# A change to a kernel

A Trainium2 kernel in raw Bass. Each change is traced through the code before it is run; then its result is given, and at the end why.

## The inputs

From the reference program:

~~~python
D_MODEL = 1024
BATCH = 1
SEQ = 256
DEPTH = 1
DEC_BATCH = 8
DEC_SEQ = 4
PAST_LEN = 2048
PAGE_SIZE = 128
POOL_WINDOWS = (2, 4, 8, 16)
POOL_GROUPS = 4
POOL_GROUP_DIM = D_MODEL // 8
D_POOL = POOL_GROUPS * POOL_GROUP_DIM
POOL_BUF = 16 - 1
RET_HEADS = 4
RET_DK = D_MODEL // 8
RET_DV = D_MODEL // 4
D_RET_K = RET_HEADS * RET_DK
D_RET_V = RET_HEADS * RET_DV
RET_CHUNK = 128
ROPE_BASE = 10000.0
IN_WIDTHS = (D_POOL, D_RET_K, D_RET_K, D_RET_V, D_RET_V, D_MODEL, D_MODEL)
D_IN = D_POOL + 2 * D_RET_K + 2 * D_RET_V + 2 * D_MODEL
N_EXPERTS = 64
TOP_K = 8
N_GROUPS = 8
TOPK_GROUPS = 4
D_EXPERT = D_MODEL // 4
ROUTED_SCALE = 2.5
N_MOD = 6
EPS = 1e-6
kernel_name = "hybrid_pool_retention_moe_decode_step"
_drawn_inputs = setup_inputs
def setup_inputs(seed: int = 0) -> dict:
    key = jax.random.key(seed)
    ks = jax.random.split(key, 32)
    nrm = jax.random.normal
    f32 = jnp.float32
    inp = {
        "x_prompt": nrm(ks[0], (BATCH, SEQ, D_MODEL), f32),
        "x_sample": nrm(ks[1], (DEC_BATCH, DEC_SEQ, D_MODEL), f32),
        "c_prompt": nrm(ks[2], (BATCH, D_MODEL), f32),
        "c_sample": nrm(ks[3], (DEC_BATCH, D_MODEL), f32),
        "state_pool": nrm(ks[4], (DEPTH, DEC_BATCH, POOL_BUF, D_POOL), f32),
        "state_ret": 0.5 * nrm(ks[5], (DEPTH, DEC_BATCH, RET_HEADS, RET_DK, RET_DV), f32),
        "w_ada": 0.5 * D_MODEL ** -0.5 * nrm(ks[6], (DEPTH, D_MODEL, N_MOD * D_MODEL), f32),
        "b_ada": 0.01 * nrm(ks[7], (DEPTH, N_MOD * D_MODEL), f32),
        "g_norm1": 1.0 + 0.01 * nrm(ks[8], (DEPTH, D_MODEL), f32),
        "w_in": D_MODEL ** -0.5 * nrm(ks[9], (DEPTH, D_MODEL, D_IN), f32),
        "w_pool_group": POOL_GROUP_DIM ** -0.5 * nrm(ks[10], (DEPTH, POOL_GROUPS, POOL_GROUP_DIM, POOL_GROUP_DIM), f32),
        "pool_scale": 1.0 + 0.1 * nrm(ks[11], (DEPTH, D_POOL), f32),
        "w_branch_pool": D_POOL ** -0.5 * nrm(ks[12], (DEPTH, D_POOL, D_MODEL), f32),
        "w_branch_ret": D_RET_V ** -0.5 * nrm(ks[13], (DEPTH, D_RET_V, D_MODEL), f32),
        "w_out": D_MODEL ** -0.5 * nrm(ks[14], (DEPTH, D_MODEL, D_MODEL), f32),
        "g_norm2": 1.0 + 0.01 * nrm(ks[15], (DEPTH, D_MODEL), f32),
        "w_router": D_MODEL ** -0.5 * nrm(ks[16], (DEPTH, D_MODEL, N_EXPERTS), f32),
        "b_router": 0.01 * nrm(ks[17], (DEPTH, N_EXPERTS), f32),
        "w_exp_gate": D_MODEL ** -0.5 * nrm(ks[18], (DEPTH, N_EXPERTS, D_MODEL, D_EXPERT), f32),
        "w_exp_up": D_MODEL ** -0.5 * nrm(ks[19], (DEPTH, N_EXPERTS, D_MODEL, D_EXPERT), f32),
        "w_exp_down": D_EXPERT ** -0.5 * nrm(ks[20], (DEPTH, N_EXPERTS, D_EXPERT, D_MODEL), f32),
        "w_sh_gate": D_MODEL ** -0.5 * nrm(ks[21], (DEPTH, D_MODEL, D_EXPERT), f32),
        "w_sh_up": D_MODEL ** -0.5 * nrm(ks[22], (DEPTH, D_MODEL, D_EXPERT), f32),
        "w_sh_down": D_EXPERT ** -0.5 * nrm(ks[23], (DEPTH, D_EXPERT, D_MODEL), f32),
        "g_final": 1.0 + 0.01 * nrm(ks[24], (D_MODEL,), f32),
    }
    return inp
def setup_inputs(seed=0):
    import zlib
    import numpy as np
    out = dict(_drawn_inputs(seed))
    spreads = {}
    factors = {}
    for name, (base, spread) in spreads.items():
        noise = np.random.default_rng([zlib.crc32(name.encode()), seed]).standard_normal(out[name].shape)
        drawn = base * np.exp(spread * noise) if base else spread * noise
        out[name] = __import__('jax').numpy.asarray(drawn.astype(out[name].dtype))
    for name, factor in factors.items():
        out[name] = (out[name] * factor).astype(out[name].dtype)
    return out
~~~

## The kernel

This version passes the check below. Parts that the changes do not touch are left out, as marked.

~~~python
import itertools
from contextlib import ExitStack
import numpy as np
import concourse.bass as bass
from concourse import mybir
ALU = mybir.AluOpType
ACT = mybir.ActivationFunctionType
F32 = mybir.dt.float32
F32R = mybir.dt.float32r
I32 = mybir.dt.int32
AX_X = mybir.AxisListType.X
P = 128
D = 1024
KD = D // P
SEQ, DEC_B, DEC_L = 256, 8, 4
NS = DEC_B * DEC_L
T = SEQ + NS
# ... lines 18 to 21 left out
G = 4
# ... lines 23 to 30 left out
DE = 256
SCALE_OUT = 2.5
EPS = 1e-6
BC = 512
RING = 3
# ... lines 36 to 148 left out
def build(nc, consts, x_prompt, x_sample, c_prompt, c_sample, state_pool, state_ret, w_ada, b_ada, g_norm1,
          w_in, w_pool_group, pool_scale, w_branch_pool, w_branch_ret, w_out, g_norm2, w_router, b_router,
          w_exp_gate, w_exp_up, w_exp_down, w_sh_gate, w_sh_up, w_sh_down, g_final,
# ... lines 152 to 155 left out
    with ExitStack() as ctx:
        def sb(name, shape):
            return ctx.enter_context(nc.sbuf_tensor(name, shape, F32))
        def sb_r(name, shape):
            return ctx.enter_context(nc.sbuf_tensor(name, shape, F32R))
        def sem(name):
            return ctx.enter_context(nc.semaphore(name))
# ... lines 163 to 174 left out
        def mb(name, shape):
            return mixer.enter_context(nc.sbuf_tensor(name, shape, F32))
        ring = mb("ring", [P, RING, KD * BC])
        split = ExitStack()
        t_hi, t_lo = ([split.enter_context(nc.sbuf_tensor(f"t_{name}{j}", [P, KD, P], F32R)) for j in range(4)]
                      for name in ("hi", "lo"))
        x_hi = split.enter_context(nc.sbuf_tensor("x_hi", [P, KD, T], F32R))
        x_lo = split.enter_context(nc.sbuf_tensor("x_lo", [P, KD, T], F32R))
        split.close()
        S = mb("S", [P, G, DEC_B, DV])
# ... lines 185 to 195 left out
        def mr(name, shape, kind=F32R):
            return mixer_r.enter_context(nc.sbuf_tensor(name, shape, kind))
        ring_lo = mr("ring_lo", [P, RING, KD * BC])
        mr("under_S", [P, G, DEC_B, DV], F32)
        under_hi = mr("under_hi", [P, KD, T])
        merged_hi = mr("merged_hi", [P, KD, T])
        mr("under_scratch", [P, 5100 - 2 * KD * T], F32)
        w_hi = [mr(f"w_hi{j}", [P, KD, P]) for j in range(3)]
        mr("under_zT", [P, Z_G, T], F32)
        under_lo = mr("under_lo", [P, KD, T])
        merged_lo = mr("merged_lo", [P, KD, T])
        mixer_r.close()
        w_gu = [None] * 5
        w_dn = [None] * 5
        for j in (2, 3):
            w_gu[j] = sb(f"w_gu{j}", [P, 2, KD, DE])
        for j in (2, 3):
            w_dn[j] = sb(f"w_dn{j}", [P, 2, D])
        w_gu[0] = sb("w_gu0", [P, 2, KD, DE])
# ... lines 215 to 222 stand in the diff
        yl = sb_r("yl", [P, D])
        oh = sb_r("oh", [P, 3, 4 * C])
        sg = sb("sg", [P, DE])
        hid = sb("hid", [P, DE])
        hidT = sb("hidT", [P, 2, 2 * C])
        ohg = sb("ohg", [P, 3, P])
        after_shared = sb("after_shared", [P, 128])
        w_gu[1] = sb("w_gu1", [P, 2, KD, DE])
        xh = sb_r("xh", [P, 2, D])
        xl = sb_r("xl", [P, 2, D])
        xs = sb_r("xs", [P, D])
        pt = [sb_r(f"pt{j}", [P, T]) for j in range(2)]
        gslot = [sb(f"gslot{j}", [P, 1]) for j in range(2)]
        keyc = sb("keyc", [P, 3, NCH])
        gatec = sb("gatec", [P, 3, NCH])
        ids = ctx.enter_context(nc.sbuf_tensor("ids", [1, NCH], I32))
        nquads = ctx.enter_context(nc.sbuf_tensor("nquads", [1, 2], I32))
        routing = ExitStack()
        def rb(name, shape):
            return routing.enter_context(nc.sbuf_tensor(name, shape, F32))
# ... lines 243 to 252 left out
        w_gu[4] = sb("w_gu4", [P, 2, KD, DE])
# ... lines 254 to 276 left out
        arow_b = hflat[:, 1792:1792 + BC]
# ... lines 278 to 293 left out
        bank = [ctx.enter_context(nc.psum_tensor(f"bank{i}", [P, 512], F32)) for i in range(8)]
        ready = [sem(f"ready{i}") for i in range(8)]
        free = [sem(f"free{i}") for i in range(8)]
# ... lines 297 to 328 left out
        mready = [sem(f"mready{i}") for i in range(8)]
        mfree = [sem(f"mfree{i}") for i in range(8)]
# ... lines 331 to 341 left out
        M = Fills()
# ... lines 343 to 362 left out
        for half in range(2):
            x_a += ring_of_six(4)
            x_ss += [ring_of_six(4) for h in range(2)]
        x_r = ring_of_six(KD)
# ... lines 367 to 374 left out
        m_sgu = M.take(2)
# ... lines 376 to 378 left out
        m_sgu.append(M.take())
# ... lines 380 to 382 left out
        m_sgu.append(M.take())
# ... lines 384 to 386 left out
        m_sd = M.take(KD)
# ... lines 388 to 441 left out
        before = list(M.count)
# ... lines 443 to 451 left out
        m_el = [M.on(B_RING[k % 2]) for k in range(KD)]
        m_nf = M.on(B_GU)
        m_cols = M.on(B_GU)
        m_y = [M.on(b) for b in (*B_RING[2:], B_T, B_C)]
        def at(q, step, base):
            return base if q is None else q * step + base
        def tiles_of(turn, s):
            return [(turn.slots[s][e], 32 * u) for e, u in
                    ((e, u) for u, e in enumerate(e for e, ns in UNIT[turn.kinds[s]] for _ in range(ns // 32)))]
        def later(f, q):
            return f[1] if q is None else q * per[f[0]] + f[1]
        def m_fill_wait(pe, f, q=None):
            if f[1] > 0:
                pe.wait_ge(mfree[f[0]], later(f, q))
        def m_read_wait(eng, f, q=None):
            eng.wait_ge(mready[f[0]], later((f[0], f[1] + 1), q))
        def m_drain_wait(eng, f, q=None):
            eng.wait_ge(mfree[f[0]], later((f[0], f[1] + 1), q))
# ... lines 470 to 475 stand in the diff
        for name in ("eps", "ada_used", "xT_sq", "h1", "rot", "qd_s", "pm", "kbl", "osq", "qblk",
                     "gated", "merged", "x1_p", "xg_p", "xg_s", "x1_sq", "acc_s", "stack", "ls_s", "lr_s", "l0_s", "lt_s", "logit",
                     "rstd_s", "h2_m", "h2_p", "h2_s", "scored", "cleared", "router_set", "x1_whole", "x2_part", "x2_done", "x2_sq", "x2_sum", "yT", "col_s", "gates_s", "yh_s", "sg_s", "xh_s", "y_act", "y_dve",
                     "tile_hi", "tile_lo", "x_hi", "x_lo", "mix_hi", "mix_lo", "under_hi", "under_lo", "merged_hi", "merged_lo",
                     "sel_s", "no_s", "chunks_s", "tables_s", "oh_s", "ohg_s", "zero_s"):
            S_[name] = sem(name)
        dve_chain = sem("dve_chain")
        N_ADA_A, N_UQK, N_V, N_FM, N_ADA_B = 4, 3, 2, 6, 8
        n_v = N_ADA_A
        n_uqk = n_v + N_V
        n_fm = n_uqk + N_UQK
        n_mix = n_fm + N_FM
        n_ada = [n_mix + j for j in (0, 1, 2, 3, 5, 6, 8, 9)]
        n_bp = n_mix + 4
        n_br = [n_mix + 7, n_mix + 10]
        n_wo = [n_mix + 11, n_mix + 12]
        x_last = {n_bp: x_a[-1], n_br[0]: x_r[3], n_br[1]: x_r[7], n_wo[0]: x_m[3], n_wo[1]: x_m[7],
                  n_ada[3]: x_ada[0], n_ada[7]: x_ada[1]}
# ... lines 494 to 496 left out
        TILES_PER_TURN = 4 * RING
        def raw_tile(t):
            return wblk(N_ADA_A + t // 4)[:, :, t % 4 * P:(t % 4 + 1) * P]
        def slot(n):
            return n % RING
        def wblk(n):
            return ring[:, slot(n), :].rearrange("p (k c) -> p k c", k=KD)
        def arrived(pe, n, more=0):
            if n == n_v:
                pe.wait_ge(first_in[0], 16)
            else:
                pe.wait_ge(ring_in[slot(n)], 16 * (n // RING + (n < n_v or slot(n) != slot(n_v))) + more)
        def mix_tile(t):
            n = n_br[t // 4] if t < 8 else n_wo[t // 4 - 2]
            return wblk(n)[:, :, t % 4 * P:(t % 4 + 1) * P]
        def mix_tile_lo(t):
            n = n_br[t // 4] if t < 8 else n_wo[t // 4 - 2]
            return ring_lo[:, slot(n), :].rearrange("p (k c) -> p k c", k=KD)[:, :, t % 4 * P:(t % 4 + 1) * P]
        def slabs(n):
            return ring[:, slot(n), :].rearrange("p (k c) -> p k c", k=2)
        def ada_slabs(g, j):
            return wada.rearrange("(k p) c -> p k c", p=P)[:, 2 * j:2 * j + 2, bass.ds(AC * g, AC)]
        def cols(w, c0):
            return w.rearrange("(k p) c -> p k c", p=P)[:, :, bass.ds(c0, BC)]
# ... lines 521 to 527 stand in the diff
            return ap.rearrange("p (k q) -> p k q", k=KD)[:, :, 64 * c:64 * c + 64]
        rat = [0]
        def part(n):
            rat[0] += n
            return rwork[:, rat[0] - n:rat[0]]
        def by_token(n):
            return part(3 * n).rearrange("p (t e) -> p t e", t=3)
        sc_s, sc_b, sc_m, sc_r, gates, sel, keys = (by_token(E) for _ in range(7))
        gtop = part(3 * NG * 8).rearrange("p (t g e) -> p t g e", t=3, g=NG)
        gsc, grep = by_token(12), by_token(12)
        gsort, gmask, gfill, etop = (by_token(8) for _ in range(4))
        wsum, winv, cols_rstd = part(3), part(3), part(3)
        e_no, e_ob, e_key, e_rank, e_cap, e_cnt, e_more = (ework[:, j:j + 1] for j in range(7))
        e_full = ework[:, 8:12]
        q_full, q_n = ework[0:1, 12:26], ework[0:1, 26:27]
        oE = ework[:, 192:192 + OVER]
        e_keys, e_above = ework[:, 64:128], ework[:, 128:192]
        def table(at_, n):
            return ctab[:, at_ - C_TIE:at_ - C_TIE + n]
        N_FRONT_STORES = 1 + 2 + 1 + G
        block = ctx.enter_context(nc.Block())
# ... lines 549 to 552 left out
        def _(sp):
# ... lines 554 to 561 left out
            def used(n):
                if n == N_ADA_A - 1:
                    read_wait(sp, 0, z_ara[0])
                if n in x_last:
                    m_read_wait(sp, x_last[n])
                if n in ada_count:
                    sp.wait_ge(S_["ada_used"], ada_count[n])
                if N_ADA_A <= n < n_mix:
                    sp.wait_ge(S_["tile_lo"], 4 * (n - N_ADA_A + 1))
            def stream(n, src):
                if n >= RING:
                    used(n - RING)
                sp.dma_start(slabs(n) if n < N_ADA_A or n in n_ada else wblk(n), src)\
                  .then_inc(ring_in[slot(n)], 16)
            def load_gate_up(dst, wg, wu, arrive):
                sp.dma_start(dst[:, 0, :, :], wg).then_inc(arrive, 16)
                sp.dma_start(dst[:, 1, :, :], wu).then_inc(arrive, 16)
# ... lines 579 to 582 left out
            for j in range(N_ADA_A):
                stream(j, ada_slabs(0, j))
            used(n_v - RING)
            for c in range(2):
                cc = slice(c * BC // 2, (c + 1) * BC // 2)
                sp.dma_start(wblk(n_v)[:, :, cc], cols(win, BC * N_UQK)[:, :, cc]).then_inc(first_in[c], 16)
            for j in range(1, N_V):
                stream(n_v + j, cols(win, BC * (N_UQK + j)))
            sp.dma_start(cst[:, C_COS:NC_COLS], consts[:, C_COS:NC_COLS]).then_inc(ld["consts"], 16)
            sp.dma_start(prow, state_pool[0].rearrange("b r c -> (b r) c")).then_inc(ld["pool"], 16)
            for j in range(N_UQK):
                stream(n_uqk + j, cols(win, BC * j))
# ... lines 595 to 597 left out
            for j in range(N_FM):
                stream(n_fm + j, cols(win, BC * (N_UQK + N_V + j)))
            sp.dma_start(new_pool_sample[0, :, 0:PB - DEC_L, :], state_pool[0, :, DEC_L:PB, :]).then_inc(stored, 16)
            def ada_stream(j):
                stream(n_ada[j], ada_slabs(1 + j // 4, j % 4))
            ada_stream(0)
            ada_stream(1)
            read_wait(sp, 0, z_fm[-1])
            sp.wait_ge(S_["tile_lo"], N_TILES)
            for h in range(G):
                sp.dma_start(S[:, h, :, :], state_ret[0, :, h].rearrange("b d e -> d b e")).then_inc(ld["state"], 16)
            ada_stream(2)
            ada_stream(3)
            used(n_bp - RING)
            sp.dma_start(ring[:, slot(n_bp), :].rearrange("p (k c) -> p k c", k=G),
                         w_branch_pool[0].rearrange("(k p) c -> p k c", p=P)).then_inc(ring_in[slot(n_bp)], 16)
            for n in z_tail:
                drain_wait(sp, 0, n)
            sp.dma_start(new_pool_prompt[0, 0], ptail[0:PB, 0, :]).then_inc(stored, 16)
            sp.dma_start(new_pool_sample[0, :, PB - DEC_L:PB, :],
# ... lines 618 to 624 stand in the diff
            ada_stream(7)
            for h in range(2):
                m_read_wait(sp, x_r[2 * h + 1])
                sp.dma_start(wblk(n_br[1])[:, :, h * BC // 2:(h + 1) * BC // 2],
                             cols(w_branch_ret[0], BC)[:, :, h * BC // 2:(h + 1) * BC // 2]).then_inc(br_in[h], 16)
            for j in range(2):
                stream(n_wo[j], cols(w_out[0], BC * j))
            for h in range(G):
# ... lines 633 to 649 stand in the diff
                sp.dma_start(w_dn[j][:, :, :], routed(j)[2]).then_inc(dn_in[j], 16)
            def expert(entry):
                return routed(sp.value_load(ids[0:1, bass.ds(entry, 1)], min_val=0, max_val=E - 1))
            def load_down(j, wd):
                sp.dma_start(w_dn[j][:, :, :], wd).then_inc(dn_in[j], 16)
            sp.wait_ge(S_["chunks_s"], 2)
            m_drain_wait(sp, m_gatec)
            m_read_wait(sp, m_sd[-1])
            def gate_up(e, j):
                load_gate_up(w_gu[j], *e[0:2], gu_in[j])
            def next_turn(turn, experts, q=None):
                for s, js in enumerate((MLL, (2, 3))):
                    m_read_wait(sp, turn.g[s], q)
                    for j in js:
                        gate_up(experts[j], j)
                    m_read_wait(sp, turn.c[s][1], q)
                    for j in js:
                        load_down(j, experts[j][2])
            def five(entry):
# ... lines 669 to 701 left out
            for c in range(2):
                sp.wait_ge(S_["y_act"], c + 1)
                sp.wait_ge(S_["y_dve"], c + 1)
                cc = slice(c * BC, (c + 1) * BC)
                sp.dma_start(yp[:, :, cc], ystage[:, 0:2, cc]).then_inc(stored, 16)
            sp.wait_ge(S_["y_act"], 3)
            ys = y_sample.rearrange("b l d -> (b l) d")
            for c in range(2):
                sp.dma_start(ys[:, c * BC:(c + 1) * BC], ystage[c * NS:(c + 1) * NS, 2, 0:BC]).then_inc(stored, 16)
            sp.wait_ge(stored, 16 * (N_FRONT_STORES + 4))
        @block.tensor
        def _(pe):
# ... lines 714 to 724 left out
            def ada(n0, z, y, between=None):
# ... lines 726 to 731 left out
                for g in range(len(z)):
                    fill_wait(pe, 0, z[g])
                    for j in range(4):
                        n = n0 + 4 * g + j
                        arrived(pe, n)
                        for kk in range(2):
                            k = 2 * j + kk
                            for c in range(4):
                                last = pe.matmul(out(0, z[g])[c * CQ:(c + 1) * CQ, :], cT[:, k, :],
                                                 slabs(n)[:, kk, c * BC:(c + 1) * BC], start=(k == 0), stop=(k == KD - 1))
# ... lines 742 to 826 left out
            def filled(ins, n):
                ins.then_inc(mready[n[0]], 1)
            def mout(n):
                return bank[n[0]]
            def slab(j):
                g, n = j // 4, n_ada[j]
                if j % 4 == 0:
                    m_fill_wait(pe, x_ada[g])
                arrived(pe, n)
                for kk in range(2):
                    k = 2 * (j % 4) + kk
                    for c in range(4):
                        last = pe.matmul(mout(x_ada[g])[c * CQ:(c + 1) * CQ, :], cT[:, k, :],
                                         slabs(n)[:, kk, c * BC:(c + 1) * BC], start=(k == 0), stop=(k == KD - 1))
                if j % 4 < 3:
                    last.then_inc(S_["ada_used"], 1)
                else:
                    filled(last, x_ada[g])
# ... lines 845 to 879 left out
            for h in range(G + 1):
                if h < G:
                    n = x_sc[h]
                    m_fill_wait(pe, n)
                    for t in range(2):
                        tt = slice(t * P, (t + 1) * P)
# ... lines 886 to 907 left out
                if h == 2 or h == G:
                    slab(h // 2 - 1)
# ... lines 910 to 922 left out
            slab(2)
# ... lines 924 to 933 left out
            slab(3)
# ... lines 935 to 938 left out
                    last = pe.matmul(mout(x_hn[h])[:, 0:T], ones, squares[:, G * et + h, :], start=(et == 0), stop=(et == 1))
                filled(last, x_hn[h])
            turn_rows(0)
            def state_update(h):
                for n in x_ss[h]:
                    m_fill_wait(pe, n)
                for j in range(2):
                    for r in range(4):
                        rows = slice(r * NS, (r + 1) * NS)
                        last = pe.matmul(mout(x_ss[h][r])[:, j * DV:(j + 1) * DV], kblk[rows, j, h * P:(h + 1) * P],
                                         v[rows, 2, h * DV:(h + 1) * DV], start=True, stop=True)
                        if j == 1:
                            filled(last, x_ss[h][r])
            arrived(pe, n_bp)
            for n in x_pg:
                m_drain_wait(pe, n)
            wbp = ring[:, slot(n_bp), :].rearrange("p (k c) -> p k c", k=G)
            pe.wait_ge(S_["kbl"], 1)
# ... lines 957 to 965 stand in the diff
            for k in range(KD):
                last = pe.matmul(mout(x_ls)[0:NSEQ, 0:E], modT[:, 3 * KD + k, :], wrt[:, k, :],
                                 start=(k == 0), stop=(k == KD - 1))
            filled(last, x_ls)
            for j in range(2):
                for t in range(4 * j, 4 * j + 4):
                    in_halves(x_r[t], t, under_hi, under_lo, "under_lo", 2)
                if j == 0:
                    pe.wait_ge(S_["stack"], 3)
                    m_drain_wait(pe, x_ls)
                    m_fill_wait(pe, x_lr)
                    for t, (t0, w) in enumerate(TOK):
                        hot = seq_hot[0][:, t0:t0 + w] if t < 2 else seq_hot[1]
                        last = pe.matmul(mout(x_lr)[0:w, t * E:(t + 1) * E], hot, shift_rows, start=True, stop=True)
                    filled(last, x_lr)
                    slab(6)
                    slab(7)
            turn_rows(1)
# ... lines 984 to 995 left out
                if f in (3, 5, 7):
                    router_pair(f - 3)
            m_fill_wait(pe, x_n2)
            pe.wait_ge(S_["acc_s"], KD - 2)
            pe.matmul(mout(x_n2)[:, 0:T], ones, sq_sum, start=True, stop=False)
            pe.wait_ge(S_["x1_sq"], KD)
            filled(pe.matmul(mout(x_n2)[:, 0:T], ones, zT[:, KD - 1, :], start=False, stop=True), x_n2)
            router_pair(KD - 2)
            m_fill_wait(pe, x_lt)
            m_drain_wait(pe, x_l0)
            for t, (t0, w) in enumerate(TOK):
                pe.matmul(mout(x_lt)[0:w, t * E:(t + 1) * E], halves[:, t0:t0 + w], stack, start=True, stop=True)
            m_drain_wait(pe, x_n2)
            for t, (t0, w) in enumerate(TOK):
                last = pe.matmul(mout(x_lt)[0:w, 3 * E + t:3 * E + t + 1], rstd[0:1, t0:t0 + w], ones[0:1, 0:1],
                                 start=True, stop=True)
            filled(last, x_lt)
            def shared_gate_up(i, k0, k1):
# ... lines 1014 to 1028 stand in the diff
            m_fill_wait(pe, m_cnt)
            for t, (t0, w) in enumerate(TOK):
                pe.matmul(mout(m_cnt)[0:E, 0:E], ones[0:w, 0:E], sel[0:w, t, :], start=(t == 0), stop=(t == 2))
            for t, (t0, w) in enumerate(TOK):
                last = pe.matmul(mout(m_cnt)[0:E, E:E + 1], sel[0:w, t, :], ones[0:w, 0:1], start=(t == 0), stop=(t == 2))
            filled(last, m_cnt)
            m_fill_wait(pe, m_rank)
            up = cst[:, C_UP:C_UP + P]
            for t, (t0, w) in enumerate(TOK):
                for b in range(t + 1):
                    last = pe.matmul(mout(m_rank)[0:w, t * E:(t + 1) * E], (up if b == t else ones)[0:TOK[b][1], 0:w],
                                     sel[0:TOK[b][1], b, :], start=(b == 0), stop=(b == t))
            filled(last, m_rank)
            shared_gate_up(1, 2, 4)
            pe.wait_ge(S_["no_s"], 1)
            m_fill_wait(pe, m_ob)
            filled(pe.matmul(mout(m_ob)[0:E, 0:1], cst[0:E, C_UP:C_UP + E], e_no, start=True, stop=True), m_ob)
            shared_gate_up(1, 4, KD)
            pe.wait_ge(S_["tables_s"], 1)
# ... lines 1048 to 1054 left out
                for t, (t0, w) in enumerate(TOK):
                    last = pe.transpose(mout(n)[0:E, t0:t0 + w], rows[0:w, t, :], ident[0:w, 0:w])
                filled(last, n)
            shared_gate_up(2, 4, KD)
            for n, rows in ((m_keyc, keyT), (m_gatec, gateT)):
                m_fill_wait(pe, n)
                m_drain_wait(pe, m_keyT if n == m_keyc else m_gateT)
                for t, (t0, w) in enumerate(TOK):
                    w = 2 * NS if t == 2 and n == m_keyc else w
                    o = mout(n)[0:w, t * NCH:(t + 1) * NCH]
                    last = pe.matmul(o, rows[:, t0:t0 + w], selc[:, :], start=True, stop=(n != m_keyc))
                    if n == m_keyc:
                        last = pe.matmul(o, ones[0:E, 0:w], selb[:, :], start=False, stop=True)
                filled(last, n)
            shared_gate_up(3, 0, KD)
            for t, (t0, w) in enumerate(TOK):
                for c in range(2):
                    n = m_hx[2 * t + c]
                    m_fill_wait(pe, n)
# ... lines 1074 to 1080 stand in the diff
                m_fill_wait(pe, m_sd[k])
                for f in range(2):
                    last = pe.matmul(mout(m_sd[k])[:, 0:T], sh_dn[:, f, k * P:(k + 1) * P], hidS[:, f, :],
                                     start=(f == 0), stop=(f == 1))
                filled(last, m_sd[k])
            def gather(n, c, width, q=None):
                m_fill_wait(pe, n, q)
                for k in range(2):
                    f0 = (2 * c + k) * P
                    o = mout(n)[:, k * width:(k + 1) * width]
                    for t in range(2):
                        pe.matmul(o, xh[:, t, f0:f0 + P], oh[:, t, 0:width], start=(t == 0), stop=False)
                        pe.matmul(o, xl[:, t, f0:f0 + P], oh[:, t, 0:width], start=False, stop=False)
                    last = pe.matmul(o, xs[:, f0:f0 + P], oh[:, 2, 0:width], start=False, stop=True)
                filled(last, n)
            def scatter(fills, ks, buf, q):
                for k in ks:
                    m_fill_wait(pe, fills[k], q)
                    pe.matmul(mout(fills[k])[:, 0:T], yh[:, k * P:(k + 1) * P], pt[buf][:, :], start=True, stop=False)
                    filled(pe.matmul(mout(fills[k])[:, 0:T], yl[:, k * P:(k + 1) * P], pt[buf][:, :],
                                     start=False, stop=True), fills[k])
            def expert_turn(turn, n_next, q=None, final=False):
                for s in range(len(turn.kinds)):
# ... lines 1104 to 1141 left out
                    for c in range(2):
                        for f in range(2):
                            for j, c0 in tiles:
                                last = pe.matmul(mout(turn.c[s][c])[c0:c0 + 32, :], hidT[:, f, c0:c0 + 32],
                                                 w_dn[j][:, f, c * BC:(c + 1) * BC], start=(f == 0), stop=(f == 1))
# ... lines 1147 to 1199 left out
        def _(act):
# ... lines 1201 to 1219 left out
            def tile_high(t, turn=0):
                if t % 4 == 0:
                    arrived(act, N_ADA_A + t // 4, turn * 16)
# ... lines 1223 to 1243 left out
            for j in range(N_V):
                for t, (t0, w) in enumerate(TOK):
# ... lines 1246 to 1248 left out
                    freed(copy(v[0:w, t, j * BC:(j + 1) * BC], src(0, n)[0:w, :]), 0, n)
# ... lines 1250 to 1271 left out
                mfreed(act.activation(squares[:, h:h + G + 1:G, 0:SEQ], msrc(n)[:, :].rearrange("p (e t) -> p e t", e=2),
                                      ACT.Square), n)
            m_read_wait(act, x_cross)
            mfreed(copy(otok, msrc(x_cross)[:, 0:DV]), x_cross)
            m_read_wait(act, x_ot)
            turned = msrc(x_ot)[:, 0:DV].rearrange("p (r t) -> p r t", r=KD)
            act.activation(squares[:, :, SEQ:T], turned, ACT.Square).then_inc(S_["osq"], 1)
            mfreed(copy(zT[:, Z_Q:Z_Q + KD, SEQ:T], turned), x_ot)
            for g in range(G):
                m_read_wait(act, x_pg[g])
                mfreed(act.activation(hT[:, g, :], msrc(x_pg[g])[:, 0:T], ACT.Copy,
                                      scale=vecT[:, V_PS + g:V_PS + g + 1]), x_pg[g])
            def ada_row(g):
                m_read_wait(act, x_ada[g])
                mfreed(copy(arow_b, msrc(x_ada[g])[:, :]), x_ada[g])
            def m_root(n, mean_of, dst):
                m_read_wait(act, n)
                mfreed(act.activation(dst, msrc(n)[:, 0:T], ACT.Sqrt, scale=1.0 / mean_of, bias=eps_col[:, 0:1]), n)
            ada_row(0)
# ... lines 1291 to 1298 stand in the diff
                    m_read_wait(act, x_ss[G - 1][3])
                if t > 2:
                    m_read_wait(act, x_r[t - 3] if t < 11 else x_m[t - 11])
                copy(w_hi[t % 3][:, :, :], mix_tile(t)).then_inc(S_["mix_hi"], 1)
            for h in range(G):
                act.wait_ge(S_["gated"], h + 1)
                copy(under_hi[:, 2 * h:2 * h + 2, :], zT[:, Z_G + 2 * h:Z_G + 2 * h + 2, :]).then_inc(S_["under_hi"], 1)
            for t in range(3):
                mix_high(t)
            m_read_wait(act, x_ls)
            mfreed(copy(shift_rows, msrc(x_ls)[0:NSEQ, 0:E]), x_ls)
            def merged_high(j):
                act.wait_ge(S_["merged"], j + 1)
                copy(merged_hi[:, j, :], zT[:, Z_A + j, :]).then_inc(S_["merged_hi"], 1)
            for j in range(3):
                mix_high(j + 3)
                merged_high(j)
            m_read_wait(act, x_lr)
            copy(shift_tok[:, 0:2, :].rearrange("p t e -> p (t e)"), msrc(x_lr)[:, 0:2 * E])
# ... lines 1318 to 1342 left out
            for f in range(2):
                m_read_wait(act, m_sgu[f])
                mfreed(act.activation(sgS[:, f, :], msrc(m_sgu[f])[:, 0:T], ACT.Silu), m_sgu[f])
# ... lines 1346 to 1351 left out
            for k in range(KD):
                m_read_wait(act, m_sd[k])
                mfreed(copy(acc[:, k, :], msrc(m_sd[k])[:, 0:T]), m_sd[k])
# ... lines 1355 to 1358 left out
            def expert_turn(turn, n_next, q=None, final=False):
                for s in range(len(turn.kinds)):
                    buf = (turn.u0 + s) % 2
                    m_read_wait(act, turn.g[s], q)
                    act.activation(sg[:, :], msrc(turn.g[s])[:, 0:DE], ACT.Silu).then_inc(S_["sg_s"], 1)
# ... lines 1364 to 1368 left out
                    for c in range(2):
                        n = turn.c[s][c]
                        m_read_wait(act, n, q)
                        act.activation(yh[:, c * BC:(c + 1) * BC], msrc(n)[:, :], ACT.Copy, scale=gslot[buf][:, 0:1])\
# ... lines 1373 to 1395 left out
            for c in range(2):
                m_read_wait(act, m_y[2 * c], all_turns)
                act.activation(ystage[:, 0, c * BC:(c + 1) * BC], msrc(m_y[2 * c])[:, :], ACT.Copy, scale=ycol[:, 0:1])\
                   .then_inc(S_["y_act"], 1)
            m_read_wait(act, m_y[4], all_turns)
            act.activation(ystage[0:2 * NS, 2, 0:BC], msrc(m_y[4])[0:2 * NS, :], ACT.Copy, scale=ycol[0:2 * NS, 2:3])\
               .then_inc(S_["y_act"], 1)
        @block.gpsimd
        def _(pool):
            pool.wait_ge(S_["rstd_s"], 1)
            by_seq = lambda ap: ap.rearrange("p (b l) -> p b l", b=DEC_B)
            for k in range(KD + 1):
                if k < KD:
                    pool.tensor_tensor(hT[:, k, :], x_g[:, k, :], inv_root, ALU.mult).then_inc(S_["h2_m"], 1)
                if k > 0:
                    pool.wait_ge(S_["h2_m"], k)
                    ks = hT[:, k - 1, SEQ:T]
                    pool.tensor_tensor(by_seq(ks), by_seq(ks), bcast(modT[:, 3 * KD + k - 1, 1:NSEQ], 2, DEC_L),
                                       ALU.add).then_inc(S_["h2_s"], 1)
            pool.wait_ge(mready[m_sgu[0][0]], m_sgu[0][1] + 1)
            pool.memset(keyc[:, :, :], 0.0).then_inc(S_["cleared"], 1)
            pool.memset(gatec[:, :, :], 0.0).then_inc(S_["cleared"], 1)
            pool.memset(pt[1][:, :].bitcast(F32), 0.0).then_inc(S_["zero_s"], 1)
            pool.wait_ge(S_["zero_s"], 1)
            pool.memset(xs[2 * NS:P, :].bitcast(F32), 0.0).then_inc(S_["zero_s"], 1)
            pool.wait_ge(S_["zero_s"], 2)
            pool.wait_ge(mready[m_sgu[3][0]], m_sgu[3][1] + 1)
            pool.memset(yh[:, :].bitcast(F32), 0.0).then_inc(S_["zero_s"], 1)
            pool.memset(yl[:, :].bitcast(F32), 0.0).then_inc(S_["zero_s"], 1)
            for k in range(1, KD - 1):
                pool.wait_ge(S_["x2_sq"], k + 1)
                if k > 1:
                    pool.wait_ge(S_["x2_sum"], k - 1)
                pool.tensor_tensor(sq2[:, 0, :], sq2[:, 0, :], sq2[:, k, :], ALU.add).then_inc(S_["x2_sum"], 1)
        @block.vector
        def _(dve):
            chain = [0]
            def link(ins):
                chain[0] += 1
                ins.then_inc(dve_chain, 1)
                dve.wait_ge(dve_chain, chain[0])
            def src(r, n):
                return bank[bk(r, n)]
            def freed(ins, r, n):
                ins.then_inc(free[bk(r, n)], 1)
            def toks(ap):
                return ap.rearrange("p k (b l) -> p k b l", b=DEC_B)
            def normed():
                link(dve.reciprocal(rstd[:, :], rstd[:, :]))
# ... lines 1445 to 1457 left out
            def mod_rows(rows_at, g):
                by_block = lambda ap: ap.rearrange("p (c f) s -> p c f s", c=4)
                rows = slice(16 * g, 16 * g + 16)
# ... lines 1461 to 1594 left out
            def state_added(h):
                for r in range(4):
                    n = x_ss[h][r]
                    m_read_wait(dve, n)
                    st = S[:, h, r:r + 5:4, :]
                    mfreed(dve.scalar_tensor_tensor(st, st, s_dec_s[h],
                                                    msrc(n)[:, :].rearrange("p (j e) -> p j e", j=2), ALU.mult, ALU.add), n)
            def a_gated(j):
                m_read_wait(dve, x_a[j])
                a = zT[:, Z_A + j, :]
                mfreed(dve.tensor_tensor(a, a, msrc(x_a[j])[:, 0:T], ALU.mult), x_a[j])
            def turned_rows(g):
                m_read_wait(dve, x_mod[g])
                mfreed(mod_rows(msrc(x_mod[g]), 1 + g), x_mod[g])
            for h in range(G):
                under_gate(h)
                if h == 0:
                    turned_rows(0)
                if h == G - 1:
                    dve.wait_ge(S_["gated"], G)
                    dve.tensor_copy(seq_hot[0], ident[0:NSEQ, 0:1].broadcast_to([NSEQ, SEQ])).then_inc(S_["stack"], 1)
                    dve.tensor_copy(seq_hot[1].rearrange("s (b l) -> s b l", b=DEC_B),
                                    bcast(ident[0:NSEQ, 1:NSEQ], 2, DEC_L)).then_inc(S_["stack"], 1)
                    dve.tensor_tensor(stack, ident[:, 0:E], ident[:, E:2 * E], ALU.add).then_inc(S_["stack"], 1)
                if h % 2 == 1:
# ... lines 1620 to 1626 stand in the diff
                   .then_inc(S_["mix_lo"], 1)
            def merged_low(j):
# ... lines 1629 to 1641 stand in the diff
                b = zT[:, Z_B + j, :]
                mfreed(dve.tensor_tensor(b, b, msrc(x_r[j])[:, 0:T], ALU.mult), x_r[j])
                m_drain_wait(dve, x_r[j])
                m_drain_wait(dve, x_a[j])
                dve.tensor_tensor(zT[:, Z_A + j, :], zT[:, Z_A + j, :], b, ALU.add).then_inc(S_["merged"], 1)
                if j > 0:
                    merged_low(j - 1)
                mix_low(j + 3)
            merged_low(KD - 1)
            turned_rows(1)
            for g in range(2):
                m_drain_wait(dve, x_mod[g])
            dve.scalar_tensor_tensor(gs2[:, :, :], modT[:, 4 * KD:5 * KD, :], 1.0,
                                     bcast(vecT[:, V_G2:V_G2 + KD], 2, NSEQ), ALU.add, ALU.mult).then_inc(S_["stack"], 1)
            by_seq = lambda ap: ap.rearrange("p (b l) -> p b l", b=DEC_B)
            def residual(z, k):
                m_read_wait(dve, z)
                m = msrc(z)
                tmp = zT[:, Z_B + 3, NS * k:NS * (k + 1)]
# ... lines 1661 to 1676 left out
            for k in range(KD):
                residual(x_m[k], k)
                if k < 5:
                    mix_low(11 + k)
# ... lines 1681 to 1731 left out
            def shared_rows(f):
                m_drain_wait(dve, m_sgu[f])
                m_read_wait(dve, m_sgu[2 + f])
                mfreed(dve.tensor_tensor(hidS[:, f, :], sgS[:, f, :], msrc(m_sgu[2 + f])[:, 0:T], ALU.mult), m_sgu[2 + f])
# ... lines 1736 to 1846 left out
            def yl_half(turn, s, c, q):
                n = turn.c[s][c]
                dve.wait_ge(S_["yh_s"], at(q, 4, 6 + 2 * (turn.u0 + s) + c + 1))
                cc = slice(c * BC, (c + 1) * BC)
                mfreed(dve.scalar_tensor_tensor(yl[:, cc], msrc(n)[:, :], gslot[(turn.u0 + s) % 2][:, 0:1],
                                                yh[:, cc].bitcast(F32), ALU.mult, ALU.subtract), n)
# ... lines 1853 to 1857 left out
            def last_unit(turn, q):
# ... lines 1859 to 1862 left out
                mfreed(dve.tensor_tensor(hid[:, :], sg[:, :], msrc(turn.g[s])[:, DE:2 * DE], ALU.mult), turn.g[s])
# ... lines 1864 to 1869 left out
            def expert_turn(turn, kinds_next, entry_next, q=None, final=False):
                for s, kind in enumerate(turn.kinds):
# ... lines 1872 to 1879 left out
                    mfreed(dve.tensor_tensor(hid[:, :], sg[:, :], msrc(turn.g[s])[:, DE:2 * DE], ALU.mult), turn.g[s])
# ... lines 1881 to 1890 left out
            for n in m_sgu:
# ... lines 1892 to 1902 left out
            for n in m_sd:
# ... lines 1904 to 1923 left out
            for c in range(2):
                m_read_wait(dve, m_y[2 * c + 1], all_turns)
                dve.tensor_scalar(ystage[:, 1, c * BC:(c + 1) * BC], msrc(m_y[2 * c + 1])[:, :], ycol[:, 1:2], None, ALU.mult)\
                   .then_inc(S_["y_dve"], 1)
_INS = ["x_prompt", "x_sample", "c_prompt", "c_sample", "state_pool", "state_ret", "w_ada", "b_ada", "g_norm1",
        "w_in", "w_pool_group", "pool_scale", "w_branch_pool", "w_branch_ret", "w_out", "g_norm2", "w_router",
        "b_router", "w_exp_gate", "w_exp_up", "w_exp_down", "w_sh_gate", "w_sh_up", "w_sh_down", "g_final"]
# ... lines 1931 to 1945 left out
~~~

## The check

Each version is built for the chip and then run in the instruction-level simulator with its race detector on. The run must end, and the outputs must be finite and agree with the reference within bounds. A version can fail by a data race, a semaphore race, a deadlock, NaN or inf, wrong values, a read of memory that it has not written, or a refusal by the build. The simulator fills memory that was never written with NaN and refuses most reads of bytes that still belong to an earlier tile.

## Change 1, to the kernel above

~~~diff
--- before.py
+++ after.py
@@ -215,8 +215,9 @@
         w_dn[0] = sb("w_dn0", [P, 2, D])
         w_dn[1] = sb("w_dn1", [P, 2, D])
         shared = ExitStack()
+        sh_g = shared.enter_context(nc.sbuf_tensor("sh_g", [P, KD, DE], F32))
         sh_dn = shared.enter_context(nc.sbuf_tensor("sh_dn", [P, 2, D], F32))
-        sh_gu = shared.enter_context(nc.sbuf_tensor("sh_gu", [P, 2, KD, DE], F32))
+        sh_u = shared.enter_context(nc.sbuf_tensor("sh_u", [P, KD, DE], F32))
         shared.close()
         xsel = sb("xsel", [P, KD, 2 * P])
         yh = sb_r("yh", [P, D])
@@ -470,6 +471,7 @@
         ld = {k: sem(f"loaded_{k}") for k in ("consts", "x", "small", "pool", "state", "wpg", "router", "tables", "swap_q", "swap_k")}
         ring_in = [sem(f"ring_in{i}") for i in range(RING)]
         first_in = [sem(f"first_in{c}") for c in range(2)]
+        br0_in = [sem(f"br0_in{h}") for h in range(2)]
         br_in = [sem(f"br_in{h}") for h in range(2)]
         stored = sem("stored")
         S_ = {}
@@ -521,7 +523,7 @@
         win, wada = w_in[0], w_ada[0]
         gu_in = [sem(f"gu_in{j}") for j in range(5)]
         dn_in = [sem(f"dn_in{j}") for j in range(5)]
-        shared_in = [sem(f"shared_in{j}") for j in range(2)]
+        sh_g_in, sh_u_in, sh_dn_in = (sem(f"sh_{name}_in") for name in ("g", "u", "dn"))
         def strided(ap):
             return ap.rearrange("p (q k) -> p k q", k=KD)
         def grouped(ap, c):
@@ -618,7 +620,10 @@
                          ptail[0:NS, 1, :]).then_inc(stored, 16)
             ada_stream(4)
             ada_stream(5)
-            stream(n_br[0], cols(w_branch_ret[0], 0))
+            used(n_br[0] - RING)
+            for h in range(2):
+                cc = slice(h * BC // 2, (h + 1) * BC // 2)
+                sp.dma_start(wblk(n_br[0])[:, :, cc], cols(w_branch_ret[0], 0)[:, :, cc]).then_inc(br0_in[h], 16)
             m_drain_wait(sp, x_s1[G - 1])
             sp.dma_start(new_ret_prompt[0, 0].rearrange("h d e -> d h e"), SP0[:, :, :]).then_inc(stored, 16)
             ada_stream(6)
@@ -633,17 +638,18 @@
                 for n in x_ss[h]:
                     m_drain_wait(sp, n)
                 sp.dma_start(new_ret_sample[0, :, h].rearrange("b d e -> d b e"), S[:, h, :, :]).then_inc(stored, 16)
+            m_read_wait(sp, x_r[KD - 1])
+            sp.dma_start(sh_g[:, :, :], w_sh_gate[0].rearrange("(k p) f -> p k f", p=P)).then_inc(sh_g_in, 16)
             sp.wait_ge(stored, 16 * N_FRONT_STORES)
             sp.dma_start(ctab[:, :], consts[0:E, C_TIE:NC_ALL]).then_inc(ld["tables"], 16)
             load_gate_up(w_gu[0], *routed(0)[0:2], gu_in[0])
             for j in range(2):
                 sp.dma_start(w_dn[j][:, :, :], routed(j)[2]).then_inc(dn_in[j], 16)
             m_read_wait(sp, x_m[KD - 1])
-            load_gate_up(sh_gu, w_sh_gate[0].rearrange("(k p) f -> p k f", p=P),
-                         w_sh_up[0].rearrange("(k p) f -> p k f", p=P), shared_in[0])
-            sp.dma_start(sh_dn[:, :, :], w_sh_down[0].rearrange("(f p) d -> p f d", p=P)).then_inc(shared_in[1], 16)
+            sp.dma_start(sh_u[:, :, :], w_sh_up[0].rearrange("(k p) f -> p k f", p=P)).then_inc(sh_u_in, 16)
             m_read_wait(sp, x_n2)
             load_gate_up(w_gu[1], *routed(1)[0:2], gu_in[1])
+            sp.dma_start(sh_dn[:, :, :], w_sh_down[0].rearrange("(f p) d -> p f d", p=P)).then_inc(sh_dn_in, 16)
             for j in (2, 3):
                 load_gate_up(w_gu[j], *routed(j)[0:2], gu_in[j])
             for j in (2, 3):
@@ -957,9 +963,9 @@
             for half in range(2):
                 features(x_a[4 * half:4 * half + 4], wbp[:, :, half * BC:(half + 1) * BC], hT, kt=G)
                 for h in (2 * half, 2 * half + 1):
+                    if half == 1:
+                        slab(2 + h)
                     state_update(h)
-            slab(4)
-            slab(5)
             pe.wait_ge(ld["router"], 32)
             m_drain_wait(pe, x_mod[0])
             m_fill_wait(pe, x_ls)
@@ -1014,15 +1020,17 @@
                 m, f = divmod(i, 2)
                 if k0 == 0:
                     m_fill_wait(pe, m_sgu[i])
+                if i == 2:
+                    pe.wait_ge(sh_u_in, 16)
                 for k in range(k0, k1):
                     if i == 0:
                         pe.wait_ge(S_["h2_p"], k + 1)
                         pe.wait_ge(S_["h2_s"], k + 1)
-                    last = pe.matmul(mout(m_sgu[i])[:, 0:T], sh_gu[:, m, k, f * P:(f + 1) * P],
+                    last = pe.matmul(mout(m_sgu[i])[:, 0:T], (sh_g, sh_u)[m][:, k, f * P:(f + 1) * P],
                                      hT[:, k, :], start=(k == 0), stop=(k == KD - 1))
                 if k1 == KD:
                     filled(last, m_sgu[i])
-            pe.wait_ge(shared_in[0], 32)
+            pe.wait_ge(sh_g_in, 16)
             shared_gate_up(0, 0, KD)
             shared_gate_up(1, 0, 2)
             pe.wait_ge(S_["sel_s"], 1)
@@ -1074,7 +1082,7 @@
                     for k in range(4):
                         last = pe.transpose(mout(n)[0:w, k * P:(k + 1) * P], hT[:, 4 * c + k, t0:t0 + w], ident)
                     filled(last, n)
-            pe.wait_ge(shared_in[1], 16)
+            pe.wait_ge(sh_dn_in, 16)
             m_drain_wait(pe, m_sgu[2])
             m_drain_wait(pe, m_sgu[3])
             for k in range(KD):
@@ -1291,8 +1299,10 @@
             for h in range(G):
                 m_root(x_hn[h], DV, zT[:, Z_U + h, :])
             def mix_high(t):
-                if t in (0, 8, 12):
-                    arrived(act, n_br[0] if t == 0 else n_wo[t // 4 - 2])
+                if t in (8, 12):
+                    arrived(act, n_wo[t // 4 - 2])
+                if t in (0, 2):
+                    act.wait_ge(br0_in[t // 2], 16)
                 if t in (4, 6):
                     act.wait_ge(br_in[t // 2 - 2], 16)
                 if t == 2:
@@ -1620,7 +1630,8 @@
                     for j in range(2 * (h - 1), 2 * (h - 1) + 4):
                         a_gated(j)
                     state_added(h - 1)
-                    state_added(h)
+                    if h == 1:
+                        state_added(h)
             def mix_low(t):
                 dve.wait_ge(S_["mix_hi"], t + 1)
                 dve.tensor_tensor(mix_tile_lo(t), mix_tile(t), w_hi[t % 3][:, :, :].bitcast(F32), ALU.subtract)\
@@ -1629,13 +1640,15 @@
                 dve.wait_ge(S_["merged_hi"], j + 1)
                 dve.tensor_tensor(merged_lo[:, j, :], zT[:, Z_A + j, :], merged_hi[:, j, :].bitcast(F32), ALU.subtract)\
                    .then_inc(S_["merged_lo"], 1)
-            mix_low(0)
             for h in range(G):
+                if h == 1:
+                    mix_low(0)
                 hh = slice(2 * h, 2 * h + 2)
                 dve.wait_ge(S_["under_hi"], h + 1)
                 dve.tensor_tensor(under_lo[:, hh, :], zT[:, Z_G + 2 * h:Z_G + 2 * h + 2, :],
                                   under_hi[:, hh, :].bitcast(F32), ALU.subtract).then_inc(S_["under_lo"], 1)
             mix_low(1)
+            state_added(G - 1)
             mix_low(2)
             for j in range(KD):
                 m_read_wait(dve, x_r[j])
~~~

### Trace

1. Hunks in diff order.
- Allocation: `sh_gu` `[P, 2, KD, DE]` splits into `sh_g` and `sh_u`; the order is now `sh_g`, `sh_dn`, `sh_u`.
- Semaphores: `br0_in[0..1]` added; `shared_in` becomes `sh_g_in`, `sh_u_in`, `sh_dn_in`.
- Sync queue: block `n_br[0]` arrives in two column halves on `br0_in`; `sh_g` loads after `x_r[KD - 1]`, `sh_u` after `x_m[KD - 1]`, `sh_dn` after `x_n2`.
- PE: `slab(4)`, `slab(5)` move before `state_update(2)`, `state_update(3)`; shared gate and up read the new buffers and wait on the new semaphores, as does shared down.
- ACT: `mix_high` waits `br0_in` at t = 0 and 2.
- DVE: `state_added(3)` and `mix_low(0)` move later.

2. Ring counts. With `N_ADA_A, N_UQK, N_V, N_FM` = 4, 3, 2, 6: `n_v` = 4, `n_mix` = 15, `n_ada` = 15, 16, 17, 18, 20, 21, 23, 24, `n_bp` = 19, `n_br` = 22, 25, `n_wo` = 26, 27. Block 22 sits in slot 1 and no longer increments `ring_in[1]`. Does a later wait miss 16? The only later slot-1 block is 25, which already uses `br_in`. Blocks 26 and 27 are in slots 2 and 0. No count shifts.

3. Halves of block 22. `used(19)` keeps the wait for `x_a[-1]`. Tiles 0 and 1 are columns 0..255, half 0; tiles 2 and 3 are half 1. ACT waits `br0_in[0]` before tile 0 and `br0_in[1]` before tile 2; each semaphore carries one DMA, so 16 means landed. DVE reads a raw tile only after `mix_hi` reaches t + 1, which follows ACT's wait. Both readers are covered.

4. Slabs. `slab(4)` waits for block 20, slot 2: occupants 2, 5, ..., 20 are seven, and the formula gives 16 * (6 + 1). `slab(5)` waits for block 21, slot 0: eight occupants, 16 * (7 + 1). Could their loads depend on the state updates now behind them? `stream(20)` needs block 17 used and `stream(21)` needs `x_ada[0]` read, both earlier. They also precede the wait for `x_a[-1]` on the queue, and that fill precedes `slab(4)` anyway. The bank of `x_ada` is in lines left out. No cycle shows.

5. `state_added(3)` after `mix_low(1)`. The ring of six takes 24 fills, so `x_r[0]` and `x_r[1]` follow `x_ss[2]` fills, and `x_r[2]` follows `x_ss[3][0]`. PE can produce `x_r[0]` and `x_r[1]` first, then waits for `state_added(3)`, which needs only `x_ss[3]` filled, earlier in PE order. `mix_low(1)` needs `mix_high(1)`, which does not wait for `x_ss[3]`. Progress holds.

6. Does DVE now write `under_lo` too early, without `state_added(3)` before it? `under_zT` is `[P, Z_G, T]`, so `under_lo` appears to lie on `zT[:, Z_G:...]`, subtracted in place; the state update reads `kblk` and `v`. `w_hi[2]`, guarded for that update, is still held by `m_read_wait(act, x_ss[G - 1][3])`. Placement of `zT` and `v` is partly unseen, but no conflict follows from the printed lines.

7. Addresses, in fp32 words per partition from the start of `ring`. Ring is 12288 and `S` 8192. `w_gu2`, `w_gu3`, `w_dn2`, `w_dn3` fill 0..12288; `w_gu0`, `w_dn0`, `w_dn1` fill 12288..20480. The shared stack then takes `sh_g` 20480..22528, `sh_dn` 22528..24576, `sh_u` 24576..26624. The total is unchanged.
`under_hi` is 20480..22784, so `sh_g` lies inside it, and its load waits for `x_r[7]`, the last `in_halves` reader of `under_hi`. Moving it ahead of the `stored` wait matters little, since `under_hi` had already overwritten those bytes. `sh_u` and `sh_dn` reach `merged_hi` and `w_hi`, and load after `x_m[7]` is filled. The loads are clear of the earlier users.

8. What follows the closed stack? `shared.close()` releases the space and `xsel`, 8 * 256 = 2048 words, takes 20480..22528; `yh` takes 22528..23552 and `yl` 23552..24576. Before the change, `sh_dn` was under `xsel`, and `yh` and `yl` covered `sh_gu[:, 0]`, the gate weights. Now they cover exactly `sh_dn`. Who writes `yh` and `yl` early? GpSimd, in code the diff does not touch:
`pool.wait_ge(mready[m_sgu[3][0]], m_sgu[3][1] + 1)`
`pool.memset(yh[:, :].bitcast(F32), 0.0)`
`pool.memset(yl[:, :].bitcast(F32), 0.0)`
The wait says that shared gate and up are done, enough when gate weights lay there.

9. When is `sh_dn` read? PE fills `m_sgu[3]` with `shared_gate_up(3, 0, KD)`, does the `m_hx` transposes, then waits `sh_dn_in` and the drains of `m_sgu[2]` and `m_sgu[3]`, and runs `m_sd[k]` for k = 0..7 with `sh_dn[:, f, k * P:(k + 1) * P]`. At k = 0, f = 0 reads 22528..22656, inside `yh`; f = 1 reads 23552..23680, inside `yl`; k = 7 ends both tiles. The memsets may start once `m_sgu[3]` is filled, strictly before these reads in PE order. Does a wait separate them? GpSimd waits for no `m_sd` fill, and PE's printed waits before `m_sd` name no `zero_s`. The engines are independent processors ordered only by semaphores, as the Trainium skill's architecture overview states. The accesses are unordered.

10. The same memsets are also unordered with the DMA into `sh_dn`: GpSimd never waits for `sh_dn_in`, and filling `m_sgu[3]` needs only `sh_g_in` and `sh_u_in`. That is a second conflict on the same bytes. On the likely timing the weights become zeros, so on a chip wrong values would also follow.

11. The new operands are legal: fp32 SBUF slices of the same shape as before for the matmuls, and `(sh_g, sh_u)[m]` chooses gate for i = 0, 1 and up for i = 2, 3, with `sh_u_in` waited before i = 2.

12. Ranking: the ring, slab and state moves hold on the printed lines. The reordering puts `sh_dn` under `yh` and `yl`, whose memsets are ordered only after gate and up. That conflict exists on every schedule and the race detector should report it before outputs are compared. The forecast is a data race between GpSimd's memset and the load or PE reads of `sh_dn`.

Verdict before the run: it fails with a data race (chance of passing: 4 in 100).

### Result

The version failed with a data race.

~~~text
RaceCondition: Single-core race (core 0)
WRITE(yh) without proper synchronization with prior op WRITE(sh_dn) that updates sh_dn_in to 16, but this WRITE only waited on sh_dn_in >= 0. The prior op is SDMA packets on HWDGE queue of SP (qSPDynamicHW) engines 0,1,2,3,4,5,6,7,8,9,10,11,12,13,14,15 (#67 on engine 0).
Prior Instruction I-170 :  SP DMACopy out=[dt.float32@sh_dn_set:[[2048, 128], [1024, 2], [1, 1024]]] in=[dt.float32@in_w_sh_down_set:[[1024, 128], [131072, 2], [1, 1024]]] queue=qSPDynamicHW mode=Copy oob_is_err=True cce_op=AluOpType.bypass single_packet=False ant_dge_precooked=True  update:S[sh_dn_in]+=16
Current Instruction I-5551 :  PL Memset wait:S[mready4]>=13 out=[dt.float32@yh_set:[[1024, 128], [1, 1024]]] mode=Const constant=0  update:S[zero_s]++1
~~~

## Trying a fix

Steps 8 to 10 found this fault. GpSimd's memset I-5551 of `yh` waits only for `mready4` >= 13, the fill of `m_sgu[3]`, and nothing for `sh_dn_in` from I-170. The repair must put `yh` and `yl` back over gate weights; exchanging them with `xsel` does that and keeps the early `sh_g` load.

~~~diff
--- before.py
+++ after.py
@@ -220,7 +220,7 @@
         sh_u = shared.enter_context(nc.sbuf_tensor("sh_u", [P, KD, DE], F32))
         shared.close()
-        xsel = sb("xsel", [P, KD, 2 * P])
         yh = sb_r("yh", [P, D])
         yl = sb_r("yl", [P, D])
+        xsel = sb("xsel", [P, KD, 2 * P])
         oh = sb_r("oh", [P, 3, 4 * C])
         sg = sb("sg", [P, DE])
~~~

`yh` and `yl` now fill 20480..22528, exactly `sh_g`, whose reads end before `m_sgu[3]` is filled, so both memsets are ordered. `xsel` fills 22528..24576, exactly `sh_dn`, its neighbour in address before the change too. All totals and later addresses stay the same, and no wait or count moves. The risk left is a second fault hidden by this one, in the moved slabs or state updates or in the early `sh_g` load over older mixer tensors that are not printed. Chance of passing: 84 in 100.

The patched version passed the check.

The run confirms that laying `yh` and `yl` on `sh_g` cures the fault; it was not run on a chip. The patch adds no wait and gives up no hunk, though none was tested alone. The forecast's "neighbour in address before the change too" is wrong: before the change, `xsel` and `sh_dn` both filled 20480..22528, the same words. Its "must" is too strong as well: ordering both memsets after the load and the last read of `sh_dn` would also remove this race. The first write of `xsel` is in left-out lines, so that it comes after the reads of `sh_dn` rests on the run.

## Why change 1 failed

The rule is that a write to reused bytes must be ordered after the old occupant's load and last read. Before the change, `yh` and `yl` lay on the gate half of `sh_gu`, which PE had finished reading by `m_sgu[3]`, so GpSimd's one wait protected both.

A chip could be harmed by change 1 (not run): the Trainium skill's overview says engines synchronize only through semaphores, so the memset can zero down weights or the load can overwrite cleared `yh` and `yl`.

The trace in hindsight. The forecast was right. Step 8 decided it by laying `yh` and `yl` on `sh_dn`; step 10 names the reported pair, the memset against the load. Step 9's pair, the memset against the PE reads, is real too, but the message does not show it. The patched version has neither, since `yh` and `yl` no longer share bytes with `sh_dn`.

Step 10 is false in "needs only `sh_g_in` and `sh_u_in`": PE also waits on `h2_p`, `h2_s`, `sel_s`, `no_s` and `tables_s` first. None of these printed waits is `sh_dn_in`, so the finding stands. Step 4 is also inexact in "needs `x_ada[0]` read": `m_read_wait` waits on `mready`, so that load needs `x_ada[0]` filled; its conclusion is unaffected.

The pass settles, in the simulator, the doubts of steps 4 to 6 that rested partly on left-out lines.

To carry over. When overlaid buffers are reordered, recompute which later tile lands on each one, and check that every early write to that tile, even in untouched code, is ordered, directly or through other waits, after the load and last read of the buffer now under it.
